# A change to a kernel

A Trainium2 kernel in raw Bass. Each change is traced through the code before it is run; then its result is given, and at the end why.

## The inputs

From the reference program:

~~~python
D_MODEL = 1024
BATCH = 1
SEQ = 256
DEPTH = 2
N_HEADS = 16
HEAD_DIM = D_MODEL // N_HEADS
ROPE_THETA = 10000.0
N_MIXERS = 2
DN_ALPHA = (2 * DEPTH) ** 0.25
DN_BETA = (8 * DEPTH) ** -0.25
LN_EPS = 1e-5
NEG = -1e30
FORCE = 1e9
NSA_KV_GROUPS = 4
NSA_HPG = N_HEADS // NSA_KV_GROUPS
NSA_KV_DIM = NSA_KV_GROUPS * HEAD_DIM
NSA_CMP_LEN = 32
NSA_CMP_STRIDE = 16
NSA_CMP_HIDDEN = 256
NSA_SEL_BLOCK = 64
NSA_SEL_TOPN = 16
NSA_WINDOW = 512
NSA_QB = 64
NSA_IN_DIM = D_MODEL + 6 * NSA_KV_DIM + 3 * N_HEADS
MOBA_BLOCK = 256
MOBA_TOPK = 3
MOBA_QB = 16
MOBA_IN_DIM = 3 * D_MODEL
N_EXPERTS = 16
N_GROUPS = 4
EXPERTS_PER_GROUP = N_EXPERTS // N_GROUPS
TOP_K = 2
D_EXPERT = 512
N_NSA_LAYERS = (DEPTH + 1) // 2
N_MOBA_LAYERS = DEPTH // 2
kernel_name = 'nsa_moba_interleaved_grouped_moe_deepnorm'
~~~

The reference program's inputs, by name, type and shape:

~~~text
x: float32 [1, 256, 1024]
nsa_w_in: float32 [1, 1024, 2608]
nsa_w_out: float32 [1, 1024, 1024]
nsa_cmp_k_w1: float32 [1, 2048, 256]
nsa_cmp_k_w2: float32 [1, 256, 64]
nsa_cmp_v_w1: float32 [1, 2048, 256]
nsa_cmp_v_w2: float32 [1, 256, 64]
nsa_cmp_k_pos: float32 [1, 32, 64]
nsa_cmp_v_pos: float32 [1, 32, 64]
moba_w_in: float32 [1, 1024, 3072]
moba_w_out: float32 [1, 1024, 1024]
router_w: float32 [1024, 16]
router_bias: float32 [16]
moe_w_gate: float32 [2, 16, 1024, 512]
moe_w_up: float32 [2, 16, 1024, 512]
moe_w_down: float32 [2, 16, 512, 1024]
ln_g: float32 [2, 2, 1024]
ln_b: float32 [2, 2, 1024]
~~~

## The kernel

This version passes the check below. Parts that the changes do not touch are left out, as marked.

~~~python
from collections import namedtuple
from contextlib import ExitStack
import numpy as np
import concourse.bass as bass
from concourse import mybir
F32 = mybir.dt.float32
F32R = mybir.dt.float32r
BF16 = mybir.dt.bfloat16
I32 = mybir.dt.int32
ALU = mybir.AluOpType
ACT = mybir.ActivationFunctionType
AX = mybir.AxisListType
P = 128
D, S = 1024, 256
T = S // P
KJ = D // P
H, DH = 16, 64
G, HPG = 4, 4
UNIT = 512
# ... lines 20 to 22 left out
CL, CS = 32, 16
NC = (S - CL) // CS + 1
CH = 256
E, EG = 16, 4
FE = 512
FJ = FE // P
PAIRS = E // 2
SLOTS = 64
ROUNDS = S // SLOTS
WBUF = 3
SLOT = 8
DUOS = PAIRS // 2
CONST = {}
# ... lines 36 to 42 left out
def constants():
    c = np.zeros((P, NCONST), np.float32)
    def put(name, a):
        at, n = CONST[name]
# ... lines 47 to 60 left out
    tiles = lambda a: a.reshape(T, P, -1).transpose(1, 0, 2)
# ... lines 62 to 77 left out
def build(nc, x, consts, w_in0, w_out0, cmp_kw1, cmp_kw2, cmp_vw1, cmp_vw2, cmp_kpos, cmp_vpos,
          w_in1, w_out1, router_w, router_b, w_gate, w_up, w_down, ln_g, ln_b, out):
    ctx = ExitStack()
    with ctx:
        def sb(name, shape, dt=F32):
            return ctx.enter_context(nc.sbuf_tensor(name, shape, dt))
        def sem(name):
            return ctx.enter_context(nc.semaphore(name))
        ring = sb("ring", [P, SLOT, KJ * UNIT])
        wh = sb("wh", [P, WBUF, UNIT], F32R)
        wl = sb("wl", [P, WBUF, UNIT], F32R)
        cst = sb("cst", [P, NCONST])
        X = sb("X", [P, T, D])
        xh = sb("xh", [P, KJ, S], F32R)
        xl = sb("xl", [P, KJ, S], F32R)
# ... lines 93 to 100 stand in the diff
        causalb = sb("causalb", [P, P], BF16)
        cmaskb = sb("cmaskb", [P, T, CS], BF16)
        over = sb("over", [1, 2], I32)
        ps = ctx.enter_context(nc.psum_tensor("ps", [P, 8, 512], F32))
        def const(name):
            at, n = CONST[name]
            return cst[:, at:at + n]
        ident = const("ident")
# ... lines 109 to 114 left out
        OT = [R6[:, 1536 + j * S:1536 + (j + 1) * S] for j in range(6)] + [R5[:, 2560 + j * S:2560 + (j + 1) * S] for j in range(2)]
        OT2 = [R6[:, 1536 + u * 512:2048 + u * 512] for u in range(3)] + [R5[:, 2560:3072]]
# ... lines 117 to 123 left out
        PTb = [R6[:, 512 * t:512 + 1024 * t].rearrange("p (a b k c) -> p a b k c", a=2, b=2, k=t + 1) for t in range(T)]
        wgt = R5[:, 2048:2432].rearrange("p (j c) -> p j c", j=KJ)
        lnw = R5[:, 0:2 * D].rearrange("p (w c) -> p w c", w=2)
        stat_kv = [R5[:, n * 1024:(n + 1) * 1024].rearrange("p (m g n) -> p m g n", m=CL // 2, g=G) for n in range(2)]
        raw = R2[:, :].rearrange("p (a g u c) -> p a g u c", a=T, g=2 * G, u=2)
        hg = R4[:, D:D + CH]
        hgT = R4[:, D + 256:D + 384].rearrange("p (k c) -> p k c", k=2)
        w2 = R4[:, D + 512:D + 768].rearrange("p (w k c) -> p w k c", w=2, k=2)
        kcT = R4[:, D + 768:D + 832]
        Pc = R4[:, D:D + 512]
        vblk = R4[:, D + 512:D + 768].rearrange("p (u c) -> p u c", u=2)
        vcols = R3[:, D + 256:D + 768].rearrange("p (k u c) -> p k u c", k=2, u=2)
        PTc = R3[:, D + 256:D + 768].rearrange("p (u t) -> p u t", u=2)
        kca = R3[:, D:D + 64]
        kcb = R3[:, D + 64:D + 128]
        kcr = R3[:, D + 128:D + 256]
# ... lines 140 to 147 stand in the diff
        posT = tiny(2 * 16).rearrange("p (w m) -> p w m", w=2)
        sums = tiny(12).rearrange("p (m a b) -> p m a b", m=3, a=2)
        nmax = tiny(8).rearrange("p (m a b) -> p m a b", m=2, a=2)
        coef = tiny(12).rearrange("p (m a b) -> p m a b", m=3, a=2)
        bst = tiny(T * 12).rearrange("p (a h s) -> p a h s", a=T, h=2)
# ... lines 153 to 165 left out
        sel = tiny(T * E).rearrange("p (a e) -> p a e", a=T)
        wsum = tiny(T)
        pos = tiny(T * E).rearrange("p (a e) -> p a e", a=T)
        gate = tiny(T * E).rearrange("p (a e) -> p a e", a=T)
        slot_gate = tiny(1)
# ... lines 171 to 177 stand in the diff
        out_done = sem("out_done")
        padded, round_over = sem("padded"), sem("round_over")
        dve_step, pool_step = sem("dve_step"), sem("pool_step")
        LS = namedtuple("LS", "xt xh xt_sb proj rope_mul roped copied tr tr_copied s_done mx exp coef scaled "
                              "pt pt_sb pv ot_sb mix ln_in")
        L = LS(*(sem(n) for n in LS._fields))
# ... lines 184 to 189 stand in the diff
        LN = namedtuple("LN", "stats rstd x_ready")
        N = LN(*(sem(f"ln_{n}") for n in LN._fields))
        def ready(k, t, w):
            return 2 * (k * T + t) + w + 1
        RT = namedtuple("RT", "xt xt_sb logits score sel pos hot table over xp xl ln_in")
# ... lines 195 to 201 stand in the diff
        NSA_COLS = [1024, 1536, 2048, 0, 512]
        ROPE0 = [2, 0]
        ROPED = [8, 8]
        LAST = [11, 12]
        U0 = [0, 7]
        OUT = [5, 6, 13, 14]
        STREAM = ([("unit", 0), ("unit", 1), ("unit", 2), ("cmp", 0), ("cmp", 1), ("unit", 3), ("unit", 4), ("unit", 5),
# ... lines 209 to 220 stand in the diff
                eng.wait_ge(cmpw_used, 1)
            elif kind == "moe":
                i, k = divmod(n, 6)
                eng.wait_ge((main.gate_done, main.up_done, main.y)[k // 2], i + 1)
            elif n in OUT:
                l, w = divmod(OUT.index(n), 2)
                eng.wait_ge(L.mix, base[l].mix + T + w + 1)
            else:
                eng.wait_ge(w_lo, chunk(n, KJ - 1) + 1)
        GATES = 5 * KJ
        chunk = lambda u, j: u * KJ + j if u < 5 else GATES + 1 + (u - 7) * KJ + j
        def wait_buffer(eng, c):
            c -= WBUF
            if c < 0:
                return
            if c == GATES:
                eng.wait_ge(L.proj, 11)
                return
            l, v, j = (0, c // KJ, c % KJ) if c < GATES else (1, (c - GATES - 1) // KJ, (c - GATES - 1) % KJ)
            if j == KJ - 1:
                eng.wait_ge(L.proj, base[l].proj + 2 * (v + 1))
            else:
                eng.wait_ge(w_used, (5 * l + v) * (KJ - 1) + j + 1)
# ... lines 244 to 254 left out
        def out_of(l, u, b):
            return ps[:, 6 + u % 2, 0:S] if l == 0 else ps[:, 6 + u % 2, b * S:(b + 1) * S]
        block = ctx.enter_context(nc.Block())
        @block.sync
        def _(sp):
            def unit_src(u):
                if u < 5:
                    return w_in0[:, NSA_COLS[u]:NSA_COLS[u] + UNIT]
                if u < 7:
                    return w_out0[:, (u - 5) * UNIT:(u - 4) * UNIT]
                if u < 13:
# ... lines 266 to 273 stand in the diff
                for h in range(2):
                    sp.dma_start(in_slot(what).rearrange("p (j n) -> p j n", j=KJ)[:, 4 * h:4 * h + 4],
                                 unit_src(u).rearrange("(j p) n -> p j n", p=P)[:, 4 * h:4 * h + 4]
                                 ).then_inc(landing(what, h)[0], 16)
            def load_cmp(s, w):
                what = ("cmp", s)
                slot_free(what)
                for h in range(2):
                    m = slice(8 * h, 8 * h + 8)
                    sp.dma_start(in_slot(what).rearrange("p (m n) -> p m n", m=CL // 2)[:, m],
                                 w.rearrange("(m p) n -> p m n", p=P)[:, m]).then_inc(landing(what, h)[0], 16)
            def expert_src(l, e, k):
                one = bass.ds(e, 1) if not isinstance(e, int) else slice(e, e + 1)
                if k < 2:
                    return (w_gate, w_up)[k][l, one].rearrange("a (p j) n -> p (a j n)", p=P)
                return w_down[l, one].rearrange("a (p k) n -> p (a k n)", p=P)
            def load_expert(n):
                what = ("moe", n)
                slot_free(what)
# ... lines 293 to 298 stand in the diff
                sp.dma_start(lnw[:, 1], ln_b[l, s:s + 1].to_broadcast([P, D])).then_inc(signal, 16)
            def spare_rounds(rd, l):
                with sp.Fori(0, ROUNDS - 1) as rho:
                    with sp.Fori(0, PAIRS) as i:
                        experts = [sp.snap(2 * i), sp.snap(2 * i + 1)]
                        sp.wait_ge(rd.gathered, sp.snap(2 * i + 2 * PAIRS * rho + 1))
                        for k in range(3):
                            for e in range(2):
                                sp.dma_start(ring[:, 2 * k + e], expert_src(l, experts[e], k)).then_inc(rd.w, 16)
                    sp.wait_ge(rd.comb, 2 * T * PAIRS * (rho + 1))
                    sp.sem_inc(round_over, 1)
            sp.dma_start(X[:, :, :], x.rearrange("(a p) c -> p a c", p=P)).then_inc(x_in, 16)
            sp.dma_start(cst[:, 0:P], consts[:, 0:P]).then_inc(ident_in, 16)
            load_unit(0)
            sp.dma_start(cst[:, P:], consts[:, P:]).then_inc(c_in, 16)
            for s, (w2_, pos_) in enumerate(((cmp_kw2, cmp_kpos), (cmp_vw2, cmp_vpos))):
                sp.dma_start(w2[:, s], w2_.rearrange("(k p) n -> p k n", p=P)).then_inc(s_in, 16)
                sp.dma_start(posT[:, s], pos_).then_inc(s_in, 16)
            sp.dma_start(wgt[:, :, :], w_in0[:, 2560:2608].rearrange("(j p) n -> p j n", p=P)).then_inc(s_in, 16)
            sp.dma_start(rw[:, :, :], router_w.rearrange("(j p) n -> p j n", p=P)).then_inc(s_in, 16)
            sp.dma_start(rb, router_b.to_broadcast([P, E])).then_inc(s_in, 16)
# ... lines 320 to 325 left out
            for l in range(2):
                B, C = base[l], rbase[l]
                ahead = SLOT - 2
                if l:
                    for u in range(7, 15):
                        load_unit(u)
                for n in range(ahead):
# ... lines 333 to 344 stand in the diff
                    sp.wait_ge(main.comb, 2 * T * PAIRS * (l + 1))
                    spare_rounds(spare[l], l)
            for a in range(T):
                sp.wait_ge(N.x_ready, ready(3, a, 1))
                sp.dma_start(out[a * P:(a + 1) * P, :], X[:, a]).then_inc(out_done, 16)
            sp.wait_ge(out_done, 16 * T)
# ... lines 351 to 355 left out
        V = [R4[:, 0:D].rearrange("p (a c) -> p a c", a=T), R4[:, :].rearrange("p (a c) -> p a c", a=T)]
        kT = R3[:, :].rearrange("p (j t) -> p j t", t=S)
        @block.tensor
        def _(pe):
            mm, tp = nc.tensor.matmul, nc.tensor.transpose
# ... lines 361 to 367 left out
            def project(l, i):
# ... lines 369 to 375 left out
                for j in range(KJ):
                    c = chunk(U0[l] + i, j)
                    pe.wait_ge(w_lo, c + 1)
                    for a in range(T):
                        to, tok = ps[:, (n + a) % 4, :], slice(a * P, (a + 1) * P)
# ... lines 381 to 383 left out
                        if j == KJ - 1:
                            last.then_inc(L.proj, 1)
# ... lines 386 to 399 left out
            def scores(l, m):
# ... lines 401 to 409 left out
                to = [ps[:, 2 * t + a, 0:2 * n].rearrange("p (b k) -> p b k", b=2) for a in range(2)]
# ... lines 411 to 423 left out
            def transpose_probs(l, m):
# ... lines 425 to 429 left out
                for a in range(2):
                    for b in range(2):
                        for k in range(m % T + 1):
                            at = (b * (m % T + 1) + k) * P
                            last = tp(ps[:, 4 + a, at:at + P], p[:, a, b, k * P:(k + 1) * P], ident)
                last.then_inc(L.pt, 1)
            def times_v(l, m):
# ... lines 437 to 449 left out
                if l == 0 and t:
                    pe.wait_ge(c_t_sb, 1)
                    rows = slice(32 * (u % 4), 32 * (u % 4) + 32)
                    last = mm(out_of(0, u, 0), vblk[rows, u // 4, :], PTc[rows, u // 4, :], start=False, stop=True,
                              skip_group_check=True)
                last.then_inc(L.pv, 1)
            def compressed_scores():
                pe.wait_ge(kct_sb, 1)
                pe.wait_ge(v_blocks, 1)
                for a in range(2):
                    mm(ps[:, 6 + a, 0:T * P], identb[:, :], bc(cmaskb[:, :, :], 2, H // 2), start=True, stop=False,
                       skip_group_check=True)
                for t in range(T):
                    for jq in range(H // 2):
                        for a in range(2):
                            h, g = slice(64 * a, 64 * a + 64), 2 * (jq // 4) + a
                            at = t * P + jq * CS
# ... lines 467 to 469 left out
            def compressed_probs_transposed():
                pe.wait_ge(c_scaled, 1)
                for u in range(2):
                    for t in range(T):
                        at = (t * 2 + u) * P
                        last = tp(ps[:, 7, u * S + t * P:u * S + (t + 1) * P], Pc[:, at:at + P], ident)
                last.then_inc(c_t, 1)
            def attention(l):
                n = ITEMS[l]
                for m in range(n + 3):
                    if m < n:
                        scores(l, m)
                    elif m < n + T:
                        pe.wait_ge(L.exp, base[l].exp + m - 1)
# ... lines 484 to 495 left out
            def mix_out(l, a, w, js):
                B, u = base[l], OUT[2 * l + w]
                for j in js:
                    if a == 0 and w == 0:
                        pe.wait_ge(L.ot_sb, B.ot_sb + j + 1)
                    if a == 0 and j % 4 == 0:
                        pe.wait_ge(*landing(("unit", u), j // 4))
# ... lines 503 to 505 left out
                if j == KJ - 1:
                    last.then_inc(L.mix, 1)
# ... lines 508 to 516 left out
            def count_before(a):
                before, ones = const("before"), const("ones")
                if a == 0:
                    mm(ps[:, 1, 0:E], before, sel[:, 0], start=True, stop=True).then_inc(R.pos, 1)
# ... lines 521 to 523 left out
                for b in range(T):
                    last = mm(ps[0:1, 7, 2 * E:3 * E], ones[:, 0:1], sel[:, b], start=(b == 0), stop=(b == T - 1))
                last.then_inc(R.pos, 1)
            def gather_tile(bank, js, n, a):
                for at, j in enumerate(js):
                    for k in range(2):
                        last = mm(ps[:, bank, at * n:(at + 1) * n], Xp[k][:, a, j, :],
                                  Pm[:, a].rearrange("p e c -> p (e c)")[:, 0:n],
                                  start=(at == 0 and a == 0 and k == 0), stop=(a == T - 1 and k == 1), skip_group_check=True)
                return last
            def gather(rd, bank, js, n):
                for at, j in enumerate(js):
                    for a in range(T):
                        for k in range(2):
                            last = mm(ps[:, bank, at * n:(at + 1) * n], Xp[k][:, a, j, :],
# ... lines 539 to 548 stand in the diff
                last.then_inc(done, 1)
            def transpose_gates(rd, e0):
                for a in range(T):
                    last = tp(ps[:, 3, a * P:(a + 1) * P], GP[:, a, e0:e0 + 2].rearrange("p e c -> p (e c)"), ident)
                last.then_inc(rd.gt, 1)
            def transpose_hidden(rd):
# ... lines 555 to 570 stand in the diff
                            last = mm(ps[:, 4 + 2 * a + w, :], PmT[:, b, a, :], Yp[k][w],
                                      start=False, stop=(k == 1), skip_group_check=True)
                        last.then_inc(rd.comb, 1)
            def experts(l):
                rd = main
                pe.wait_ge(rd.onehot, DUOS * l + 1)
                for bank in range(4):
                    gather_tile(bank, (2 * bank, 2 * bank + 1), 4 * SLOTS, 1).then_inc(rd.gathered, 1)
                for i in range(PAIRS):
                    n, g = PAIRS * l + i, DUOS * l + i // 2
                    chunks = [("moe", 6 * n + k) for k in range(6)]
                    slots = [in_slot(c) for c in chunks]
                    more = i // 2 + 1 < DUOS
                    part = 2 * (i % 2)
                    for w, done in ((0, rd.gate_done), (1, rd.up_done)):
                        for e in range(2):
                            pe.wait_ge(*landing(chunks[2 * w + e], 0))
                        if w and i % 2 and more:
# ... lines 589 to 595 stand in the diff
                                pe.wait_ge(rd.y_lo, 2 * n)
                            transpose_gates(rd, 2 * (i % 2))
                    if i == 0:
# ... lines 599 to 616 stand in the diff
                combine(rd, 1, (2 * PAIRS * (l + 1) - 1, 2 * PAIRS * (l + 1)))
            def spare_round(rd, rho):
                with pe.Fori(0, PAIRS) as i:
                    n1 = pe.snap(i + PAIRS * rho + 1)
                    pe.wait_ge(rd.onehot, n1)
                    for half_ in range(2):
                        gather(rd, 2 + half_, range(4 * half_, 4 * half_ + 4), 2 * SLOTS)
                    pe.wait_ge(rd.xe, n1)
                    pe.wait_ge(rd.xa, n1)
                    pe.wait_ge(rd.w, 96 * n1)
                    to_hidden(0, XeT[0], 0, [ring[:, 0], ring[:, 1]], rd.gate_done)
                    to_hidden(1, XeT[0], 0, [ring[:, 2], ring[:, 3]], rd.up_done)
                    pe.wait_ge(rd.gp, n1)
# ... lines 630 to 632 left out
                    pe.wait_ge(rd.gsum, n1)
                    pe.wait_ge(rd.ht_sb, n1)
# ... lines 635 to 637 left out
            for l in range(2):
# ... lines 639 to 645 left out
                if l == 0:
# ... lines 647 to 658 left out
                    for w in range(2):
                        for h in range(2):
                            pe.wait_ge(*landing(("cmp", w), h))
                    pe.wait_ge(stat_done, 8)
                    for m in range(CL // 2):
                        for w in range(2):
                            last = mm(ps[64 * w:64 * w + 64, 6, 0:CH], stat_kv[w][:, m].rearrange("p g n -> p (g n)"),
                                      in_slot(("cmp", w))[:, m * CH:(m + 1) * CH], start=(m == 0), stop=(m == CL // 2 - 1))
# ... lines 667 to 670 left out
                    transpose_roped(0, 4)
                    transpose_roped(0, 5)
                    pe.wait_ge(gelu, 1)
                    for k in range(2):
                        last = tp(ps[:, 7, k * P:(k + 1) * P], hg[:, k * P:(k + 1) * P], ident)
# ... lines 676 to 688 stand in the diff
                        mm(ps[0:64, 6, 0:DH], hgT[:, k, 0:64], w2[:, 0, k, :], start=(k == 0), stop=(k == 1))
                    for u in range(2):
                        for k in range(2):
# ... lines 692 to 697 stand in the diff
                    tp(ps[:, 7, 256:320], kcr[0:64, :], ident[0:64, 0:64]).then_inc(kct, 1)
                else:
                    for r in range(0, 8, 2):
                        transpose_roped(1, r)
                        transpose_roped(1, r + 1)
# ... lines 703 to 718 left out
                pe.wait_ge(R.xl, C.xl + 2)
# ... lines 720 to 724 left out
                pe.wait_ge(R.xl, C.xl + 2 * T)
# ... lines 726 to 732 left out
        def _(act):
            copy = nc.scalar.copy
            def transposed(dst, a, signal, at, done):
                act.wait_ge(signal, at + 2 * a + 1)
                copy(dst[:, 0:4, a * P:(a + 1) * P], ps[:, 4 + 2 * a, :].rearrange("p (j t) -> p j t", j=4)).then_inc(done, 1)
            def split_hi(u, j):
                c = chunk(u, j)
                if j % 4 == 0:
                    act.wait_ge(*landing(("unit", u), j // 4))
                wait_buffer(act, c)
                copy(wh[:, c % WBUF], in_slot(("unit", u))[:, j * UNIT:(j + 1) * UNIT]).then_inc(w_hi, 1)
            def tr_copy(l, r):
# ... lines 745 to 754 left out
                copy(dst, ps[:, 4 + r % 2, 0:n * P].rearrange("p (b t) -> p b t", b=n)).then_inc(L.tr_copied, 1)
            def copy_rows(rd, xe, bank, js, n):
                copy(xe[:, js.start:js.stop, 0:n], ps[:, bank, :].rearrange("p (j c) -> p j c", c=n)).then_inc(rd.xa, 1)
            def silu(rd):
                nc.scalar.activation(sg, ps[:, 0, :], ACT.Silu).then_inc(rd.silu, 1)
            def scale_y(rd, w):
                nc.scalar.activation(Yp[0][w], ps[:, 2 + w, :], ACT.Copy, scale=slot_gate).then_inc(rd.y_hi, 1)
            def experts(l):
                rd, g0 = main, DUOS * l
                for part in (1, 3):
                    act.wait_ge(rd.gathered, 4 * g0 + part + 1)
                    copy_rows(rd, XeT[0], part, range(2 * part, 2 * part + 2), 4 * SLOTS)
                for i in range(PAIRS):
                    n, g = PAIRS * l + i, DUOS * l + i // 2
                    act.wait_ge(rd.gate_done, n + 1)
                    silu(rd)
                    act.wait_ge(rd.gsum, n + 1)
                    act.wait_ge(rd.y0, n + 1)
# ... lines 773 to 775 left out
                    if i // 2 + 1 < DUOS:
                        part = 2 * (i % 2) + 1
                        act.wait_ge(rd.gathered, 4 * g + 4 + part + 1)
                        copy_rows(rd, XeT[(i // 2 + 1) % 2], 1, range(2 * part, 2 * part + 2), 4 * SLOTS)
            def spare_round(rd, rho):
                with act.Fori(0, PAIRS) as i:
                    n1 = act.snap(i + PAIRS * rho + 1)
                    act.wait_ge(rd.gathered, 2 * n1)
                    copy_rows(rd, XeT[0], 3, range(4, 8), 2 * SLOTS)
                    act.wait_ge(rd.gate_done, n1)
                    silu(rd)
                    act.wait_ge(rd.gsum, n1)
                    act.wait_ge(rd.y0, n1)
# ... lines 789 to 791 left out
            for l in range(2):
                B, C = base[l], rbase[l]
                for n in range(4):
                    act.wait_ge(L.xt, B.xt + n + 1)
                    a, w = divmod(n, 2)
                    copy(xh[:, 4 * w:4 * w + 4, a * P:(a + 1) * P], ps[:, n, :].rearrange("p (j t) -> p j t", j=4)
                         ).then_inc(L.xh, 1)
                if l == 0:
                    for i in range(5):
                        for j in range(KJ):
                            split_hi(i, j)
                            if i == 1 and j in (1, 3):
                                n = j // 2
                                act.wait_ge(L.proj, B.proj + n + 1)
                                copy(raw[:, n], bc(ps[:, n, :].rearrange("p (g c) -> p g c", g=2 * G), 2, 2)).then_inc(L.copied, 1)
# ... lines 807 to 809 left out
                            if i in (2, 3) and j in (4, 7):
                                n = 2 * (i - 1) + j // 7
                                act.wait_ge(L.proj, B.proj + n + 1)
                                act.wait_ge(L.rope_mul, n - 1)
                                c = 256 * (n // 2 - 1)
# ... lines 815 to 823 stand in the diff
                    copy(hgT, ps[:, 7, 0:2 * P].rearrange("p (k c) -> p k c", k=2)[:, :, 0:64]).then_inc(hgt_sb, 1)
# ... lines 825 to 832 stand in the diff
                    act.wait_ge(kct, 1)
                    copy(kcT, ps[:, 7, 256:320]).then_inc(kct_sb, 1)
                else:
                    def values(c):
                        act.wait_ge(L.proj, B.proj + 9 + c)
                        copy(V[1][:, c % 2, (c // 2) * UNIT:(c // 2 + 1) * UNIT], ps[:, c % 4, :]).then_inc(L.copied, 1)
# ... lines 839 to 864 left out
                def rows_hi(a, w):
                    c = slice(64 * w, 64 * w + 64)
                    act.wait_ge(N.x_ready, ready(2 * l, a, w))
                    copy(Xp[0][:, a, :, c], X[:, a].rearrange("p (c j) -> p j c", j=KJ)[:, :, c]).then_inc(R.xp, 1)
# ... lines 869 to 877 left out
                with act.If(most > SLOTS):
                    act.wait_ge(main.comb, 2 * T * PAIRS * (l + 1))
                    with act.Fori(0, ROUNDS - 1) as rho:
                        spare_round(spare[l], rho)
                        act.wait_ge(spare[l].comb, 2 * T * PAIRS * (rho + 1))
                        act.sem_inc(round_over, 1)
        @block.gpsimd
        def _(pool):
            tt = nc.gpsimd.tensor_tensor
# ... lines 887 to 891 left out
            def weigh(rd, e0, n):
                return tt(GP[:, :, 0:n], Pm[:, :, 0:n], bc(gate[:, :, e0], 3, SLOTS), ALU.mult).then_inc(rd.gp, 1)
            def experts(l):
                rd = main
                for g in range(DUOS):
                    n = DUOS * l + g
                    pool.wait_ge(rd.onehot, n + 1)
                    if g:
                        pool.wait_ge(rd.gt, 2 * n)
                    weigh(rd, slice(4 * g, 4 * g + 4), 4)
            def spare_round(rd, rho):
                with pool.Fori(0, PAIRS) as i:
                    pool.wait_ge(rd.onehot, pool.snap(i + PAIRS * rho + 1))
# ... lines 905 to 909 left out
            for l in range(2):
                B, C = base[l], rbase[l]
                for r in range(8):
                    pool.wait_ge(L.rope_mul, B.rope_mul + r + 1)
                    n = 256 if l == 0 and r < 4 else UNIT
                    tt(stage[r % 2][:, 0:n], stage[r % 2][:, 0:n], rope_b[r % 2][:, 0:n], ALU.add).then_inc(L.roped, 1)
                    if l == 0 and r == 7:
                        pool.wait_ge(kc_rope, 1)
                        n = 64
                        tt(kcr[0:n, :].rearrange("p (u c) -> p u c", u=2), bc(kca[0:n, :], 1, 2), bc(kcb[0:n, :], 1, 2),
                           ALU.add).then_inc(kc_add, 1)
                for m in range(ITEMS[l]):
                    pool.wait_ge(L.coef, B.coef + m + 1)
                    tt(probs(m), probs(m), bc(coef[:, m % 3], 3, (m % T + 1) * P), ALU.mult).then_inc(L.scaled, 1)
                for k in (2 * l, 2 * l + 1):
                    for t in range(T):
                        pool.wait_ge(N.stats, k * T + t + 1)
                        tt(rstd[:, t:t + 1], ve[:, t:t + 1], half[:, t:t + 1], ALU.pow).then_inc(N.rstd, 1)
                        if k == 2 * l:
                            for w in range(2):
                                c = slice(64 * w, 64 * w + 64)
                                pool.wait_ge(R.xp, C.xp + 2 * t + w + 1)
                                tt(Xp[1][:, t, :, c], X[:, t].rearrange("p (c j) -> p j c", j=KJ)[:, :, c],
                                   Xp[0][:, t, :, c], ALU.subtract).then_inc(R.xl, 1)
# ... lines 934 to 945 left out
        def _(dve):
            tt, ts, copy = nc.vector.tensor_tensor, nc.vector.tensor_scalar, nc.vector.tensor_copy
# ... lines 948 to 983 left out
            def rope(l, r):
# ... lines 985 to 994 left out
                src, to, to_b = ps[:, n % 4, 0:nh * DH], stage[r % 2][:, 0:nh * DH], rope_b[r % 2][:, 0:nh * DH]
                if l == 0 and nh == 8:
                    src = src.rearrange("p (a i c) -> p a i c", a=2, i=4)
                    to, to_b = (v.rearrange("p (i a c) -> p a i c", a=2, i=4) for v in (to, to_b))
                else:
                    src, to, to_b = (v.rearrange("p (h c) -> p h c", h=nh) for v in (src, to, to_b))
# ... lines 1001 to 1097 left out
            def one_hot(rd, e0, n):
                return tt(Pm[:, :, 0:n], bc(bc(const("slot"), 1, n), 1, T), bc(pos[:, :, e0], 3, SLOTS), ALU.is_equal
                          ).then_inc(rd.onehot, 1)
            def copy_rows(rd, xe, bank, js, n):
                copy(xe[:, js.start:js.stop, 0:n], ps[:, bank, :].rearrange("p (j c) -> p j c", c=n)).then_inc(rd.xe, 1)
            def hidden(rd):
                by_row = lambda v: v.rearrange("p (c k) -> p k c", k=FJ)
                tt(hid.rearrange("p (k c) -> p k c", k=FJ), by_row(sg), by_row(ps[:, 1, :]), ALU.mult).then_inc(rd.h, 1)
            def copy_hidden(rd):
                copy(hT, ps[:, 0, :].rearrange("p (k c) -> p k c", k=FJ)).then_inc(rd.ht_sb, 1)
            def slot_tables(rd, b):
                gt = ps[:, 3, 0:T * P]
                ts(PmT[:, b], gt.rearrange("p (a c) -> p a c", a=T), 0.0, None, ALU.is_gt)
                nc.vector.tensor_reduce(slot_gate, gt, AX.X, ALU.add).then_inc(rd.gsum, 1)
            def rest_y(rd, w):
                stt(Yp[1][w], ps[:, 2 + w, :], slot_gate, Yp[0][w], ALU.mult, ALU.subtract).then_inc(rd.y_lo, 1)
            def experts(l):
                rd, g0 = main, DUOS * l
                for part in (0, 2):
                    dve.wait_ge(rd.gathered, 4 * g0 + part + 1)
                    copy_rows(rd, XeT[0], part, range(2 * part, 2 * part + 2), 4 * SLOTS)
                for i in range(PAIRS):
                    n, g = PAIRS * l + i, DUOS * l + i // 2
                    more = i // 2 + 1 < DUOS
                    if more and i % 2 == 0:
                        dve.wait_ge(rd.gathered, 4 * g + 4)
                        dve.wait_ge(rd.gp, g + 1)
                        one_hot(rd, slice(2 * i + 4, 2 * i + 8), 4)
                    dve.wait_ge(rd.gt, n + 1)
                    slot_tables(rd, i % 2)
                    dve.wait_ge(rd.silu, n + 1)
                    dve.wait_ge(rd.up_done, n + 1)
                    hidden(rd)
                    dve.wait_ge(rd.ht, n + 1)
                    copy_hidden(rd)
                    if more:
                        part = 2 * (i % 2)
                        dve.wait_ge(rd.gathered, 4 * g + 4 + part + 1)
                        copy_rows(rd, XeT[(i // 2 + 1) % 2], 1, range(2 * part, 2 * part + 2), 4 * SLOTS)
                    for w in range(2):
                        dve.wait_ge(rd.y_hi, 2 * n + w + 1)
                        rest_y(rd, w)
            def spare_round(rd, rho):
                ts(pos, pos, float(-SLOTS), None, ALU.add).then_inc(rd.shift, 1)
                with dve.Fori(0, PAIRS) as i:
# ... lines 1143 to 1145 left out
                    dve.wait_ge(rd.gathered, 2 * n1)
                    copy_rows(rd, XeT[0], 2, range(0, 4), 2 * SLOTS)
                    dve.wait_ge(rd.silu, n1)
                    dve.wait_ge(rd.up_done, n1)
                    hidden(rd)
                    dve.wait_ge(rd.ht, n1)
                    copy_hidden(rd)
                    dve.wait_ge(rd.gt, n1)
                    slot_tables(rd, 0)
                    for w in range(2):
                        dve.wait_ge(rd.y_hi, dve.snap(2 * i + 2 * PAIRS * rho + w + 1))
                        rest_y(rd, w)
            for l in range(2):
                B, C = base[l], rbase[l]
                if l == 0:
                    for a in range(T):
                        split_x(0, a)
                    for i in range(5):
                        for j in range(KJ):
                            if i == 1 and j == 0:
                                mask_copies()
                            split_lo(i, j)
                            if i >= 2 and j in (2, 5):
                                rope(0, 2 * (i - 2) + j // 5)
# ... lines 1170 to 1177 stand in the diff
                    n = 64
                    rope_mul(ps[0:n, 6, 0:DH], kca[0:n, :], kcb[0:n, :], const("ccos")[0:n, :], const("csin")[0:n, :]
                             ).then_inc(kc_rope, 1)
                    for a in range(2):
                        last = ts(vblk[:, :, a * DH:(a + 1) * DH], ps[:, 6, DH:3 * DH].rearrange("p (u c) -> p u c", u=2),
# ... lines 1183 to 1185 left out
                    for t in range(T):
                        last = ts(gates[:, t, 0:H], gates[:, t, 0:H], const("valid")[:, t:t + 1], None, ALU.mult)
# ... lines 1188 to 1195 left out
                for m in range(n + 4):
# ... lines 1197 to 1202 left out
                    if 2 <= m < n + 2:
                        dve.wait_ge(L.pt, B.pt + m - 1)
                        copy(PTb[m % T].rearrange("p a b k c -> p a (b k c)"), ps[:, 4:6, 0:2 * P * (m % T + 1)]).then_inc(L.pt_sb, 1)
# ... lines 1206 to 1209 left out
                    if m >= 4 and m % T:
                        dve.wait_ge(L.pv, B.pv + m - 3)
                        u = (m - 4) // T
                        if l == 0:
                            copy(OT[u], ps[:, 6 + u % 2, 0:S]).then_inc(L.ot_sb, 1)
                        else:
                            copy(OT2[u], ps[:, 6 + u % 2, :]).then_inc(L.ot_sb, 2)
# ... lines 1217 to 1231 left out
                one_hot_tile(1).then_inc(main.onehot, 1)
# ... lines 1233 to 1235 left out
                with dve.If(most > SLOTS):
                    dve.wait_ge(main.comb, 2 * T * PAIRS * (l + 1))
                    with dve.Fori(0, ROUNDS - 1) as rho:
                        spare_round(spare[l], rho)
                        dve.wait_ge(spare[l].comb, 2 * T * PAIRS * (rho + 1))
# ... lines 1241 to 1251 left out
def kernel(**inputs):
# ... lines 1253 to 1269 left out
    for name, v in arrays.items():
        v = np.ascontiguousarray(v)
        feed[f"in_{name}"] = v
        args.append(nc.dram_tensor(f"in_{name}", v.shape, mybir.dt.from_np(v.dtype), kind="ExternalInput").ap())
    args.append(nc.dram_tensor("out", (S, D), F32, kind="ExternalOutput").ap())
# ... lines 1275 to 1277 left out
~~~

## The check

Each version is built for the chip and then run in the instruction-level simulator with its race detector on. The run must end, and the outputs must be finite and agree with the reference within bounds. A version can fail by a data race, a semaphore race, a deadlock, NaN or inf, wrong values, a read of memory that it has not written, or a refusal by the build. The simulator fills memory that was never written with NaN and refuses most reads of bytes that still belong to an earlier tile. The race detector takes semaphore waits and drains, with what follows from them, as order. Queue order serves between TensorE's matmuls and transposes, except in the row-tile case below; on another engine it does not order a compute instruction's write after an earlier compute instruction's read, whatever the distance. It also counts as data races, when nothing orders them, two engines on one PSUM bank and 32-partition quadrant, reads included; two matmuls from different row tiles of one tiling mode into one bank and quadrant; and two Pool instructions in which different Q7 cores both read or both write the same 16 partitions, the cores being counted from each operand's start partition. A wait on an engine's compute instruction covers its earlier compute instructions. Most reads of SBUF or PSUM bytes last written under another tensor's name are refused, padding included.

## Change 1, to the kernel above

~~~diff
--- before.py
+++ after.py
@@ -93,8 +93,9 @@
         R2 = sb("R2", [P, T * D])
         R3 = sb("R3", [P, T * D])
         R4 = sb("R4", [P, T * D])
-        R5 = sb("R5", [P, 3 * D])
-        R6 = sb("R6", [P, 3 * D])
+        R56 = sb("R56", [P, 6 * D])
+        R5, R6 = R56[:, 0:3 * D], R56[:, 3 * D:6 * D]
+        extra = R56[:, 2 * D:6 * D]
         small = sb("small", [P, 832])
         rw = sb("rw", [P, KJ, E])
         identb = sb("identb", [P, P], BF16)
@@ -140,8 +141,11 @@
         hid = R4[:, 0:FE]
         sg = R4[:, FE:2 * FE]
         hT = R4[:, 2 * FE:3 * FE].rearrange("p (k c) -> p k c", k=FJ)
+        gate_w = wh[:, 1:3].rearrange("p b c -> p (b c)").rearrange("p (j k c) -> p j k c", j=KJ, k=2)
+        gate_T = R3[:, D + 768:D + 1024]
+        both = R4[:, D + 832:D + 896]
         Pm = wh[:, 0].rearrange("p (a e c) -> p a e c", a=T, e=4)
-        GP = R6[:, 0:512].rearrange("p (a e c) -> p a e c", a=T, e=4)
+        GP = R4[:, 3 * FE:4 * FE].rearrange("p (a e c) -> p a e c", a=T, e=4)
         PmT = wl[:, 2].rearrange("p (b a c) -> p b a c", b=2, a=T)
         Yp = [[wh[:, 1 + w] for w in range(2)], [wl[:, w] for w in range(2)]]
         gates = tiny(T * 3 * H).rearrange("p (a h) -> p a h", a=T)
@@ -171,7 +175,7 @@
         cmax = tiny(T * H)
         csum = tiny(T * H)
         x_in, ident_in, c_in, s_in = sem("x_in"), sem("ident_in"), sem("c_in"), sem("s_in")
-        landed = [[sem(f"landed{s}_{h}") for h in range(2)] for s in range(SLOT)]
+        landed = [[sem(f"landed{s}_{h}") for h in range(2)] for s in range(SLOT + 1)]
         w_hi, w_lo, w_used = sem("w_hi"), sem("w_lo"), sem("w_used")
         cmpw_used = sem("cmpw_used")
         bconst = sem("bconst")
@@ -184,6 +188,7 @@
         base = [LS(*[0] * len(LS._fields)),
                 LS(xt=4, xh=4, xt_sb=4, proj=11, rope_mul=8, roped=8, copied=7, tr=8, tr_copied=8, s_done=16, mx=16, exp=16,
                    coef=16, scaled=16, pt=16, pt_sb=16, pv=16, ot_sb=8, mix=4, ln_in=32)]
+        gates_t, gates_t_sb = sem("gates_t"), sem("gates_t_sb")
         kcvc_t, stat_done, gelu, hg_t, hgt_sb, w2_done, kc_rope, kc_add, kct, kct_sb, v_blocks = (
             sem(n) for n in "kcvc_t stat_done gelu hg_t hgt_sb w2_done kc_rope kc_add kct kct_sb v_blocks".split())
         c_scored, c_less, c_exp, c_scaled, c_t, c_t_sb = (sem(f"cmp_{n}") for n in "scored less exp scaled t t_sb".split())
@@ -195,7 +200,7 @@
         R = RT(*(sem(f"route_{n}") for n in RT._fields))
         rbase = [RT(*[0] * len(RT._fields)), RT(xt=4, xt_sb=4, logits=T, score=T, sel=T, pos=T, hot=1, table=1, over=1,
                                                xp=2 * T, xl=2 * T, ln_in=32)]
-        RD = namedtuple("RD", "gate_done up_done gathered onehot gp silu h xe xa gt gsum ht ht_sb y0 y y_hi y_lo comb")
+        RD = namedtuple("RD", "gate_half gate_done up_done gathered onehot gp silu h xe xa gt gsum ht ht_sb y0 y y_hi y_lo comb")
         main = RD(*(sem(f"{n}_main") for n in RD._fields))
         XD = namedtuple("XD", "w " + " ".join(RD._fields) + " shift")
         spare = [XD(*(sem(f"{n}_more{l}") for n in XD._fields)) for l in range(2)]
@@ -209,12 +214,30 @@
                    ("unit", 6)] + [("moe", n) for n in range(6 * PAIRS)] + [("unit", u) for u in range(7, 15)]
                   + [("moe", 6 * PAIRS + n) for n in range(6 * PAIRS)])
         AT = {what: c for c, what in enumerate(STREAM)}
+        LASTROUND = 6 * PAIRS - 6
+        EARLY = (SLOT + 1, SLOT + 2)
+        def places_of_stream():
+            slots, before, line = [], [], [(None, n) for n in range(SLOT)]
+            for what in STREAM:
+                if what[0] == "moe" and what[1] % (6 * PAIRS) == SLOT:
+                    held, n = None, SLOT
+                else:
+                    if what[0] != "moe":
+                        line = [x for x in line if x[1] != SLOT]
+                    held, n = line.pop(0)
+                slots.append(n)
+                before.append(held)
+                line.append((what, n))
+            return slots, before
+        SLOT_OF, BEFORE = places_of_stream()
+        in_halves = lambda what: what[0] != "moe" or what[1] % (6 * PAIRS) >= LASTROUND or what[1] % (6 * PAIRS) in EARLY
         def in_slot(what):
-            return ring[:, AT[what] % SLOT]
+            n = SLOT_OF[AT[what]]
+            return ring[:, n] if n < SLOT else extra
         def landing(what, h):
             c = AT[what]
-            n = sum(1 for b in range(c % SLOT, c + 1, SLOT) if h == 0 or STREAM[b][0] != "moe")
-            return landed[c % SLOT][h], 16 * n
+            n = sum(1 for b in range(c + 1) if SLOT_OF[b] == SLOT_OF[c] and (h == 0 or in_halves(STREAM[b])))
+            return landed[SLOT_OF[c]][h], 16 * n
         def wait_consumed(eng, what):
             kind, n = what
             if kind == "cmp":
@@ -266,8 +289,11 @@
                     return w_in1[:, (u - 7) * UNIT:(u - 6) * UNIT]
                 return w_out1[:, (u - 13) * UNIT:(u - 12) * UNIT]
             def slot_free(what):
-                if AT[what] >= SLOT:
-                    wait_consumed(sp, STREAM[AT[what] - SLOT])
+                if BEFORE[AT[what]]:
+                    wait_consumed(sp, BEFORE[AT[what]])
+                elif SLOT_OF[AT[what]] == SLOT:
+                    l = what[1] // (6 * PAIRS)
+                    sp.wait_ge(L.mix, base[l].mix + 2 * T)
             def load_unit(u):
                 what = ("unit", u)
                 slot_free(what)
@@ -293,6 +319,19 @@
                 i, k = divmod(n, 6)
                 l, i = divmod(i, PAIRS)
                 sp.dma_start(in_slot(what), expert_src(l, 2 * i + k % 2, k // 2)).then_inc(landing(what, 0)[0], 16)
+            def load_halves(n):
+                for h in range(2):
+                    for e in range(2):
+                        what = ("moe", n + e)
+                        i, k = divmod(n + e, 6)
+                        l, i = divmod(i, PAIRS)
+                        if h == 0 and k in (3, 4) and i == 1:
+                            sp.wait_ge(main.gate_half, l + 1)
+                        elif h == 0 or i == 1:
+                            slot_free(what)
+                        c = slice(2 * D * h, 2 * D * (h + 1))
+                        sp.dma_start(in_slot(what)[:, c], expert_src(l, 2 * i + k % 2, k // 2)[:, c]
+                                     ).then_inc(landing(what, h)[0], 16)
             def load_ln(k, signal):
                 l, s = k // 2, k % 2
                 sp.dma_start(lnw[:, 0], ln_g[l, s:s + 1].to_broadcast([P, D])).then_inc(signal, 16)
@@ -333,12 +372,15 @@
                     load_expert(6 * PAIRS * l + n)
                 sp.wait_ge(L.pt, B.pt + ITEMS[l])
                 load_ln(2 * l, L.ln_in)
-                for n in range(ahead, 8):
+                for n in range(ahead, SLOT + 1):
                     load_expert(6 * PAIRS * l + n)
                 sp.wait_ge(N.x_ready, ready(2 * l, T - 1, 1))
                 load_ln(2 * l + 1, R.ln_in)
-                for n in range(8, 6 * PAIRS):
+                load_halves(6 * PAIRS * l + SLOT + 1)
+                for n in range(SLOT + 3, LASTROUND):
                     load_expert(6 * PAIRS * l + n)
+                for n in range(LASTROUND, 6 * PAIRS, 2):
+                    load_halves(6 * PAIRS * l + n)
                 sp.wait_ge(R.over, C.over + 1)
                 most = sp.value_load(over[0:1, 0:1], min_val=0, max_val=S)
                 with sp.If(most > SLOTS):
@@ -539,10 +581,15 @@
                                       Pm[:, a].rearrange("p e c -> p (e c)")[:, 0:n],
                                       start=(a == 0 and k == 0), stop=(a == T - 1 and k == 1))
                 last.then_inc(rd.gathered, 1)
-            def to_hidden(to, xe, at, slots, done, parts=()):
+            def to_hidden(to, xe, at, slots, done, parts=(), second=(), half_done=None):
                 for j in range(KJ):
                     if j % 2 == 0 and parts:
                         pe.wait_ge(*parts[j // 2])
+                    if j == KJ // 2:
+                        if half_done:
+                            last.then_inc(half_done, 1)
+                        for what in second:
+                            pe.wait_ge(*landing(what, 1))
                     for e in range(2):
                         last = mm(ps[64 * e:64 * e + 64, to, :], xe[:, j, at + 64 * e:at + 64 * e + 64],
                                   slots[e][:, j * UNIT:(j + 1) * UNIT], start=(j == 0), stop=(j == KJ - 1))
@@ -555,16 +602,19 @@
                 for k in range(FJ):
                     last = tp(ps[:, 0, k * P:(k + 1) * P], hid[:, k * P:(k + 1) * P], ident)
                 last.then_inc(rd.ht, 1)
-            def from_hidden(rd, slots, order):
-                for k, w in order:
+            def from_hidden(rd, slots, order, second=None):
+                for n, (k, w) in enumerate(order):
+                    if second and n == 4:
+                        for to in second:
+                            pe.wait_ge(*landing(to, 1))
                     for e in range(2):
                         at = (2 * k + w) * UNIT
                         last = mm(ps[64 * e:64 * e + 64, 2 + w, :], hT[:, k, 64 * e:64 * e + 64], slots[e][:, at:at + UNIT],
                                   start=(k == 0), stop=(k == FJ - 1))
                     if k == FJ - 1:
                         last.then_inc((rd.y0, rd.y)[w], 1)
-            def combine(rd, b, counts):
-                for w in range(2):
+            def combine(rd, b, counts, ws=range(2)):
+                for w in ws:
                     pe.wait_ge(rd.y_lo, counts[w])
                     for a in range(T):
                         for k in range(2):
@@ -589,7 +639,8 @@
                             pe.wait_ge(rd.xa, 2 * g + 3)
                         to_hidden(w, XeT[i // 2 % 2], P * (i % 2), slots[2 * w:2 * w + 2], done,
                                   [((rd.xe, rd.xa)[p % 2], 2 * g + 1 + p // 2) for p in range(4)] if w == 0 and i % 2 == 0
-                                  else ())
+                                  else (), [c for c in chunks[2 * w:2 * w + 2] if in_halves(c)],
+                                  rd.gate_half if i == 0 and w == 0 else None)
                         if w == 0:
                             pe.wait_ge(rd.gp, g + 1)
                             if i:
@@ -599,18 +650,25 @@
                         pe.wait_ge(R.over, rbase[l].over + 1)
                         seed(7, 1, 1, True)
                     if i:
-                        combine(rd, (i - 1) % 2, (2 * n - 1, 2 * n))
+                        combine(rd, (i - 1) % 2, (2 * n - 1, 2 * n), range(2) if more else (0,))
                     pe.wait_ge(rd.h, n + 1)
                     transpose_hidden(rd)
                     if more:
                         pe.wait_ge(rd.onehot, g + 2)
                         gather(rd, 1, (2 * part, 2 * part + 1), 4 * SLOTS)
+                    else:
+                        combine(rd, (i - 1) % 2, (2 * n - 1, 2 * n), (1,))
                     pe.wait_ge(rd.ht_sb, n + 1)
                     pe.wait_ge(rd.gsum, n + 1)
                     for e in range(2):
                         pe.wait_ge(*landing(chunks[4 + e], 0))
-                    from_hidden(rd, slots[4:6], [(k, w) for k in range(FJ) for w in range(2)] if i < PAIRS - 1 else
-                                [(k, w) for w in range(2) for k in range(FJ)])
+                        if i == 1 and in_halves(chunks[4 + e]):
+                            pe.wait_ge(*landing(chunks[4 + e], 1))
+                    if i < PAIRS - 1:
+                        from_hidden(rd, slots[4:6], [(k, w) for k in range(FJ) for w in range(2)])
+                    else:
+                        from_hidden(rd, slots[4:6], [(k, w) for h in range(2) for w in range(2) for k in (2 * h, 2 * h + 1)],
+                                    chunks[4:6])
                     if more:
                         pe.wait_ge(rd.xe, 2 * g + 2 + i % 2 + 1)
                         gather(rd, 1, (2 * part + 2, 2 * part + 3), 4 * SLOTS)
@@ -676,13 +734,13 @@
                     last.then_inc(hg_t, 1)
                     pe.wait_ge(L.rope_mul, B.rope_mul + ropes(0, 6))
                     pe.wait_ge(w_lo, GATES + 1)
-                    for a in range(T):
+                    n = 0
+                    for xs in (xh, xl):
                         for j in range(KJ):
-                            for k, (xs, ws) in enumerate(((xh, wh), (xh, wl), (xl, wh))):
-                                cols = ws[:, GATES % WBUF, j * 3 * H:(j + 1) * 3 * H]
-                                last = mm(ps[:, 10 % 4, a * 64:a * 64 + 3 * H], xs[:, j, a * P:(a + 1) * P], cols,
-                                          start=(j == 0 and k == 0), stop=(j == KJ - 1 and k == 2))
-                    last.then_inc(L.proj, 1)
+                            last = mm(ps[0:P, 2, 0:S], gate_w[:, j].rearrange("p k c -> p (k c)"), xs[:, j, :],
+                                      start=(n == 0), stop=(n == 2 * KJ - 1))
+                            n += 1
+                    last.then_inc(gates_t, 1)
                     pe.wait_ge(hgt_sb, 3)
                     pe.wait_ge(s_in, 112)
                     for k in range(2):
@@ -692,6 +750,11 @@
                             last = mm(ps[:, 6, (1 + u) * DH:(2 + u) * DH], vcols[:, k, u],
                                       w2[:, 1, k, :], start=(k == 0), stop=(k == 1))
                     last.then_inc(w2_done, 1)
+                    pe.wait_ge(gates_t_sb, 1)
+                    for a in range(T):
+                        last = mm(ps[:, 2, S + a * 64:S + a * 64 + 3 * H], gate_T[:, a * P:(a + 1) * P], both[:, 0:3 * H],
+                                  start=(a == 0), stop=True, skip_group_check=True)
+                    last.then_inc(L.proj, 1)
                     transpose_roped(0, 6)
                     transpose_roped(0, 7)
                     pe.wait_ge(kc_add, 1)
@@ -815,9 +878,9 @@
                                 copy(V[0][:, n % 2, c:c + 256], ps[:, n % 4, 256:512]).then_inc(L.copied, 1)
                             if i in (3, 4) and j in (1, 2):
                                 tr_copy(0, 2 * (i - 3) + j - 1)
-                    wait_buffer(act, GATES)
+                    wait_buffer(act, GATES + 1)
                     act.wait_ge(s_in, 112)
-                    copy(wh[:, GATES % WBUF, 0:KJ * 3 * H], wgt[:, :, :].rearrange("p j c -> p (j c)")).then_inc(w_hi, 1)
+                    copy(gate_w[:, :, 0, 0:3 * H], wgt[:, :, :]).then_inc(w_hi, 1)
                     tr_copy(0, 4)
                     tr_copy(0, 5)
                     act.wait_ge(hg_t, 1)
@@ -825,8 +888,10 @@
                     for k in range(2):
                         copy(vcols[:, k].rearrange("p u (i c) -> p u i c", i=4),
                              bc(ps[:, 7, k * P + 64:(k + 1) * P].rearrange("p (u c) -> p u c", u=2), 2, 4)).then_inc(hgt_sb, 1)
+                    act.wait_ge(gates_t, 1)
+                    copy(gate_T, ps[:, 2, 0:S]).then_inc(gates_t_sb, 1)
                     act.wait_ge(L.proj, B.proj + 11)
-                    nc.scalar.activation(gates, ps[:, 2, 0:128].rearrange("p (a h) -> p a h", a=T)[:, :, 0:3 * H],
+                    nc.scalar.activation(gates, ps[:, 2, S:S + 128].rearrange("p (a h) -> p a h", a=T)[:, :, 0:3 * H],
                                          ACT.Sigmoid).then_inc(L.copied, 1)
                     tr_copy(0, 6)
                     tr_copy(0, 7)
@@ -1170,8 +1235,9 @@
                             if i in (2, 3) and j in (3, 6):
                                 windows(i - 2, j // 6)
                     dve.wait_ge(w_hi, GATES + 1)
-                    tt(wl[:, GATES % WBUF, 0:KJ * 3 * H], wgt[:, :, :].rearrange("p j c -> p (j c)"),
-                       wh[:, GATES % WBUF, 0:KJ * 3 * H], ALU.subtract).then_inc(w_lo, 1)
+                    nc.vector.memset(gate_w[:, :, :, 3 * H:64].bitcast(F32), 0.0)
+                    tt(both, ident[:, 0:64], ident[:, 64:128], ALU.add)
+                    tt(gate_w[:, :, 1, 0:3 * H], wgt[:, :, :], gate_w[:, :, 0, 0:3 * H], ALU.subtract).then_inc(w_lo, 1)
                     for r in (6, 7):
                         rope(0, r)
                     dve.wait_ge(w2_done, 1)
~~~

### Trace

1. The diff, hunk by hunk.
- R5 and R6 become views of one tensor `R56`; `extra = R56[:, 2*D:6*D]` covers R5 columns 2048-3071 and all of R6.
- New views: `gate_w` (wh buffers 1 and 2), `gate_T` (R3 1792-2047), `both` (R4 1856-1919). GP moves to R4 1536-2047.
- Semaphores: `landed` gains a ninth pair, plus `gates_t`, `gates_t_sb` and `gate_half` (in main and in both spares).
- Slots are computed by `places_of_stream`; `landing`, `slot_free` and `load_halves` follow.
- PE: `to_hidden` and `from_hidden` wait for second halves; the combine of the last rounds is split.
- NSA gates: one stacked 128-column projection into bank 2, a copy by Act, then two small matmuls into bank 2 at column 256.

2. Slot assignment. The stream starts with 9 entries (units 0-2, cmp 0-1, units 3-6) over 8 slots, so unit 6 takes slot 0, and moe 0..7 take slots 1..7,0. moe 8 matches `what[1] % 48 == 8` and takes slot 8 with `held=None`. The line then has nine entries with moe 0 at its head, so moe 9 reuses moe 0's slot and moe 10 reuses moe 1's. Slot 8 comes back for moe 17, 26, 35 and 44. At unit 7 the filter drops the slot-8 entry (moe 44), and units 7-14 take the slots of 39-43 and 45-47. In layer 1, moe 8 opens slot 8 again. No entry is handed out twice.

3. Is `extra` free when moe 8 lands? SP waits `L.mix` at `base[l].mix + 4`, which is 4 and then 8, the last mix increments of each layer. PE makes them after its reads of OT and, earlier, PTb and wgt. The DVE copies into those went through `pt_sb` and `ot_sb` to PE. `lnw` covers R5 0-2047 and misses `extra`. GP, the visible MoE tenant of R6, moved out. The layouts in lines 109-114 and 117-123 are left out, so no other tenant can be checked there. In layer 1 the printed rewrites of that area follow layer-1 PE work, after moe 44 was consumed.

4. GP at R4 1536-2047. `hT` ends at 1536, so they touch without overlap. Older tenants are w2/vblk (1536-1791), kcT (1792-1855), `both` and, in layer 1, `V[1]`, all read by PE in the attention part. Pool writes GP after `rd.onehot`, which DVE raises after routing that needed later PE matmuls. Layer 1's copies into `V[1]` wait for `L.proj`, behind PE's last read of GP. Closed.

5. Landing counts. `landing(what, h)` counts loads of that slot, restricted for h=1 to `in_halves`. Loads made in two parts are units, cmp, moe 9-10 and moe 42-47 of each layer; `load_halves(9)` and the loop 42, 44, 46 issue exactly those moe loads, and `range(11, 42)` the ones between. Slot 8: h=0 targets are 16..80 in layer 0 for 8, 17, 26, 35, 44, and the first h=1 target is 16, at moe 44. These agree with the increments.

6. The early half write. For moe 9 and 10 with h=0, SP waits `main.gate_half >= l+1`, not the full consumption. PE raises it at `j == KJ // 2` of pair 0's gate on the matmul of j=3, e=1. Reads so far cover columns 0-2047 of both gate slots; the write covers `2*D*h`, also 0-2047. For h=1, i==1, so `slot_free` waits `gate_done` from moe 0 and moe 1 before columns 2048-4095 go. Could the first half's increment mix with moe 0's? PE had waited moe 0's landing first. PE reads moe 9 with a second wait at j=4 and moe 10 with both waits before `from_hidden` (`i == 1 and in_halves`). Closed. Pair 0 needs only moe 0-5, issued before this wait, so no cycle arises.

7. Last pair, moe 42-47. h=0 waits for the old tenant (moe n-9, wholly consumed), h=1 follows. The order is (0,0),(1,0),(0,1),(1,1),(2,0),(3,0),(2,1),(3,1); the columns of the first four end at 2048, and the wait stands at n==4. `y0` goes with (3,0) and `y` with (3,1). Banks 2 and 3 hold separate groups, so k==0 starts do not clear each other.

8. Split combine, i=6 and 7. w=1 now runs after `transpose_hidden`. It reads `Yp[k][1]` and `PmT[:, b]` for pair i-1. Act rewrites `Yp[0][1]` only after `rd.y` of pair i, later on PE. DVE rewrites that PmT half only after the next pair's `gt`, also later. Its count 2n was already awaited before `transpose_gates`. Banks 5 and 7 stay PE accumulators here. No hazard appears.

9. Does `gate_w` overwrite live weights? Buffers 1 and 2 held chunks 37 and 38. `wait_buffer(act, 41)` checks c=38, v=4, j=6: `w_used >= 4*7+6+1 = 35`, which covers both. DVE writes after `w_hi`, so it inherits that. Layer 1's chunk 41 reuses buffer 2, but Act has by then waited `L.proj` 11, after the gate matmuls.

10. Are all 128 stationary columns written? Act fills 0-47 of the hi half, DVE 0-47 of the lo half, and the memset covers 48-63 of both. The three DVE instructions are independent, and `w_lo` on the last covers the earlier ones, `both` included. `ident` is reached through PE's earlier transposes and `w_used`. The memset goes through `bitcast(F32)`; a zero has the same bits, and no printed line refuses it, though the builder's rule on it is not shown.

11. Arithmetic. ps rows 0-63 hold hi·(xh+xl) and rows 64-127 lo·(xh+xl). `both[p,c]` is 1 at p=c and p=c+64, so `gate_T.T @ both` adds the halves for tokens a*128.. . The old sum plus lo·lo results.

12. Bank 2. The first group fills columns 0-255; Act copies it, then PE waits `gates_t_sb` before writing 256-303 and 320-367. a=0 starts; by the Trainium skill's PSUM page that clears the bank's bits, so a=1 overwrites at clear bits. Act's sigmoid reads after `L.proj` 11. Ropes 6 and 7 read projections 8 and 9 in banks 0 and 1, so no other reader meets PE in bank 2.

13. Cycle test: Act does the hgT and vcols copies before `gates_t`; PE raises `gates_t` before waiting `hgt_sb` 3, then `gates_t_sb`. Each wait is met by earlier work. The visible declarations add up to about 150 semaphores, below the skill's 256. SBUF does not grow.

14. Weighing. No fault was found in the printed lines. The riskiest new access is the half write into a slot still being read, closed by `gate_half` on the j=3 matmul and by the matching column split. What remains open is hidden tenants of R6, R3 and R4 and the bitcast memset. The forecast is that the version passes.

Verdict before the run: it passes the check (chance of passing: 81 in 100).

### Result

The version passed the check. It also gave the right result on a Trainium2 chip.

## Why change 1 passed

A near version failed with a data race:

~~~text
PsumBankConflict: PSUM bank conflict (core 0): PE WRITE(ps) and the earlier PE WRITE(ps) both use PSUM bank 2, partitions 0-31, and nothing orders them: the earlier instruction is PE instruction #345 and engine PE is only synchronized with PE instructions through #338. PSUM collision: two Tensor Engine matmuls from different row tiles (stationary operands at SBUF partitions 0 and 64, tiling mode 64x128) write the same PSUM bank quadrant (partitions 0-127 and 0-127) without ordering. The PE array runs different row tiles of one tiling mode concurrently; on trn2 this is NRT error 1004 (PSUM_COLLISION) at 4 or more fp32 columns per matmul and silently wrong sums at 1-2 columns.
[cut]
~~~

From that version to this one:

~~~diff
--- before.py
+++ after.py
@@ -144,4 +144,5 @@
         gate_w = wh[:, 1:3].rearrange("p b c -> p (b c)").rearrange("p (j k c) -> p j k c", j=KJ, k=2)
         gate_T = R3[:, D + 768:D + 1024]
+        both = R4[:, D + 832:D + 896]
         Pm = wh[:, 0].rearrange("p (a e c) -> p a e c", a=T, e=4)
         GP = R4[:, 3 * FE:4 * FE].rearrange("p (a e c) -> p a e c", a=T, e=4)
@@ -752,9 +753,6 @@
                     pe.wait_ge(gates_t_sb, 1)
                     for a in range(T):
-                        for k in range(2):
-                            rows = slice(64 * k, 64 * k + 3 * H)
-                            last = mm(ps[:, 2, S + a * 64:S + a * 64 + 3 * H], gate_T[rows, a * P:(a + 1) * P],
-                                      ident[rows, rows], start=(a == 0 and k == 0), stop=(a == T - 1 and k == 1),
-                                      skip_group_check=True)
+                        last = mm(ps[:, 2, S + a * 64:S + a * 64 + 3 * H], gate_T[:, a * P:(a + 1) * P], both[:, 0:3 * H],
+                                  start=(a == 0), stop=True, skip_group_check=True)
                     last.then_inc(L.proj, 1)
                     transpose_roped(0, 6)
@@ -1238,4 +1236,6 @@
                                 windows(i - 2, j // 6)
                     dve.wait_ge(w_hi, GATES + 1)
+                    nc.vector.memset(gate_w[:, :, :, 3 * H:64].bitcast(F32), 0.0)
+                    tt(both, ident[:, 0:64], ident[:, 64:128], ALU.add)
                     tt(gate_w[:, :, 1, 0:3 * H], wgt[:, :, :], gate_w[:, :, 0, 0:3 * H], ALU.subtract).then_inc(w_lo, 1)
                     for r in (6, 7):
~~~

The easiest place to break is the joining of the hi and lo halves of the gate projection in PSUM bank 2. `gate_T` holds hi products in rows 0-63 and lo products in rows 64-127, and both must be added into the same 48 columns.

This version does it with one matmul per token tile, `gate_T[:, a * P:(a + 1) * P]` against `both[:, 0:3 * H]`. The contraction covers all 128 partitions, so there is one row tile and the sum happens inside the array. `both` has a 1 at p=c and p=c+64.

The near version used `rows = slice(64 * k, 64 * k + 3 * H)`, so its stationary operands started at partitions 0 and 64 and both wrote bank 2. The message reports that: row tiles 0 and 64, tiling mode 64x128, bank 2, partitions 0-127, unordered. It gives no source line, but these are the only matmuls that the repair replaces, and the version without them passed.

The rule comes from the message, and the Trainium skill's PSUM page agrees: TensorE writes from different row tiles of one tiling mode into one bank and quadrant, with nothing ordering them, raise the collision error. Queue order does not protect them.

Full-height reading also takes in rows 48-63 and 112-127, where `both` is zero in the columns used; the memset of `3 * H:64` makes those products zero as well. A run of this version, with the full-height `both` matmul, without the memset: not run.

The trace in hindsight. The forecast was right. One detail of step 3 is false: in the printed code PE does not read `wgt`. Act and DVE read it to fill `gate_w`, and PE's wait on `w_lo` at `GATES + 1` covers those reads, so the step's conclusion stands. The step closest to the decisive place is 11, which shows that `both` adds the two halves, with step 12 on bank 2. Neither asks whether the joining matmuls occupy different row tiles; step 12 tests the bits that a=0 clears and that "no other reader meets PE in bank 2", so the main risk was not closed by argument.

Step 3 left tenants in unprinted lines open, and step 12's banks for ropes 6 and 7 rest partly on the left-out start of `rope`. The pass settles that the build accepts the bitcast memset and that the checker finds no conflict with hidden tenants; the chip result was right too.

To carry over. When a change sums two stacked halves in PSUM, check the start partitions of the stationary operands: halves at partitions 0 and 64 written as separate matmuls of one tiling mode into one bank and quadrant are different row tiles and collide when nothing orders them, while one 128-partition contraction does not.
